# A change to a kernel

A Trainium2 kernel in raw Bass. Each change is traced through the code before it is run; then its result is given, and at the end why.

## The inputs

From the reference program:

~~~python
D_MODEL = 1024
BATCH = 1
SEQ = 128
DEPTH = 2
DEC_BATCH = 1
DEC_SEQ = 512
PAST_LEN = 128
GRID_W = 64
N_EVEN = (DEPTH + 1) // 2
N_ODD = DEPTH // 2
EPS = 1e-6
Q_BLOCK = 128
ROPE_BASE = 10000.0
B_HEADS = 8
B_KV_HEADS = 2
B_HEAD_DIM = 64
A_HEADS = 4
A_QK_DIM = 64
A_V_DIM = 128
A_CHUNK = 64
EVEN_IN = B_HEADS * B_HEAD_DIM + 2 * B_KV_HEADS * B_HEAD_DIM + A_HEADS * (2 * A_QK_DIM + 2 * A_V_DIM) + 4 * A_HEADS
EVEN_MIX = B_HEADS * B_HEAD_DIM + A_HEADS * A_V_DIM
C_HEADS = 8
C_Q_LORA = 384
C_KV_LORA = 256
C_NOPE = 64
C_ROPE = 32
C_V = 64
D_RNN = 512
RG_BLOCKS = 8
RG_BW = D_RNN // RG_BLOCKS
RG_C = 8.0
CONV_W = 4
CONV_LEFT = 2
ODD_IN = C_Q_LORA + C_KV_LORA + C_ROPE + 2 * D_RNN
ODD_MIX = C_HEADS * C_V + D_RNN
N_EXPERTS = 16
EXPERT_FF = 512
EC_CAPACITY = 2
kernel_name = 'hybrid_diffusion_prefix_step'
~~~

The reference program's inputs, by name, type and shape:

~~~text
x_prompt: float32 [1, 128, 1024]
x_sample: float32 [1, 512, 1024]
state_mlstm_C: float32 [1, 1, 2, 4, 64, 128]
state_mlstm_n: float32 [1, 1, 2, 4, 64]
state_mlstm_m: float32 [1, 1, 2, 4]
cache_gqa_k: float32 [1, 1, 128, 2, 64]
cache_gqa_v: float32 [1, 1, 128, 2, 64]
cache_mla_ckv: float32 [1, 1, 128, 256]
cache_mla_krope: float32 [1, 1, 128, 32]
state_rglru_h: float32 [1, 1, 2, 512]
c: float32 [1, 1024]
c_ctx: float32 [1024]
norm1_w: float32 [2, 1024]
norm2_w: float32 [2, 1024]
final_norm_w: float32 [1024]
ada_w: float32 [2, 1024, 6144]
ada_b: float32 [2, 6144]
ev_w_in: float32 [1, 1024, 2320]
ev_w_out: float32 [1, 1024, 1024]
gqa_q_norm: float32 [1, 64]
gqa_k_norm: float32 [1, 64]
mlstm_gate_b: float32 [1, 16]
mlstm_norm_w: float32 [1, 512]
od_w_in: float32 [1, 1024, 1696]
od_w_out: float32 [1, 1024, 1024]
mla_q_norm: float32 [1, 384]
mla_kv_norm: float32 [1, 256]
mla_w_uq: float32 [1, 384, 768]
mla_w_ukv: float32 [1, 256, 1024]
rg_conv_w: float32 [1, 4, 512]
rg_conv_b: float32 [1, 512]
rg_wa: float32 [1, 2, 8, 64, 64]
rg_ba: float32 [1, 2, 512]
rg_wx: float32 [1, 2, 8, 64, 64]
rg_bx: float32 [1, 2, 512]
rg_lambda: float32 [1, 2, 512]
router_w: float32 [2, 1024, 16]
exp_w_gate: float32 [2, 16, 1024, 512]
exp_w_up: float32 [2, 16, 1024, 512]
exp_w_down: float32 [2, 16, 512, 1024]
~~~

## The kernel

This version passes the check below. Parts that the changes do not touch are left out, as marked.

~~~python
import itertools
import math
from contextlib import ExitStack
import concourse.bass as bass
from concourse import mybir
F32 = mybir.dt.float32
F32R = mybir.dt.float32r
U32 = mybir.dt.uint32
I32 = mybir.dt.int32
BF16 = mybir.dt.bfloat16
ALU = mybir.AluOpType
ACT = mybir.ActivationFunctionType
AX = mybir.AxisListType
P = 128
D = 1024
KD = D // P
NS, NP = 512, 128
NT = NS + NP
TILES = NT // P
ST = NS // P
PT = ST
# ... lines 22 to 32 left out
CH, CQL, CKVL, CNOPE, CROPE, CV = 8, 384, 256, 64, 32, 64
CQK = CNOPE + CROPE
DR, RGB, RGW = 512, 8, 64
ODD_IN = CQL + CKVL + CROPE + 2 * DR
ODD_TOK = CQL + CKVL + CROPE
NE, FF = 16, 512
CAPS, CAPP = NS * 2 // NE, NP * 2 // NE
CAP = CAPS + CAPP
FB = FF // P
class Steps:
    def __init__(self, eng, sem):
        self.eng, self.sem, self.n = eng, sem, 0
    def __call__(self, ins):
        self.n += 1
        ins.then_inc(self.sem, 1)
        return self.n
    def wait(self):
        self.eng.wait_ge(self.sem, self.n)
    def link(self, ins):
        self(ins)
        self.wait()
# ... lines 54 to 68 left out
def build(nc, A, O):
    ctx = ExitStack()
    with ctx:
        place = {}
        def sb(name, shape, dt=F32):
            t = ctx.enter_context(nc.sbuf_tensor(name, shape, dt))
            place[name] = nc.sbuf_base - 4 * math.prod(shape[1:])
            return t
# ... lines 77 to 79 left out
        def sem(name):
            in_use.append(nc.alloc_semaphore(name))
            return in_use[-1]
# ... lines 83 to 86 left out
        def dram(name, shape):
            return nc.dram_tensor(name, shape, F32, kind="Internal").ap()
        x_rows = dram("x_rows", [NT, D])
        xm_rows = dram("xm_rows", [NT, D])
        mod_rows = dram("mod_rows", [2, 2, 6 * D])
        ring = sb("ring", [P, 6, 4096])
        xT = sb("xT", [P, KD, NT])
        xr = sb("xr", [P, TILES, D])
        proj = sb("proj", [P, TILES, PROJ_W])
        ident = sb("ident", [P, P])
        small = sb("small", [P, 640])
        hold = sb("hold", [P, 2, D])
        psum = ctx.enter_context(nc.psum_tensor("psum", [P, 8, 512], F32))
        def bank(n, w=512):
            return psum[:, n, 0:w]
# ... lines 102 to 113 left out
        xm = sb("xm", [P, 2, D])
# ... lines 115 to 172 left out
                    own = Steps(dve, s["own"])
# ... lines 174 to 176 left out
                    dve.sem_inc(s["rows"], 1)
# ... lines 178 to 204 left out
        XM = Carve(xm[:, :, :].rearrange("p a b -> p (a b)"))
        tabs, wqk, kc = XM(ST, 2, BD), XM(2, BD), XM(P)
# ... lines 207 to 215 left out
        ML_AT = R2.at
# ... lines 217 to 227 left out
        def values_of(t, lo=0, n=AH):
            return proj[:, t, C_VA + 129 * lo:C_VA + 129 * (lo + n)].rearrange("p (h e) -> p h e", e=AV + 1)
        def front(x_in, w_in):
# ... lines 231 to 241 left out
            UB = 4
            N = NCUT * TILES
# ... lines 244 to 436 left out
                    own = Steps(act, s["aown"])
# ... lines 438 to 514 left out
                    own = Steps(dve, s["own"])
# ... lines 516 to 532 left out
                            dve.tensor_tensor(low[:, k:k + 2, :], raw[:, k:k + 2, :], high[:, k:k + 2, :], ALU.subtract).then_inc(s["wlow"], 1)
# ... lines 534 to 547 left out
                            dve.tensor_scalar(proj[:, t, C_KA:C_KA + 256], src[:, 0:256], AQ ** -0.5, None, ALU.mult).then_inc(s["half"], 1)
# ... lines 549 to 583 left out
                            dve.sem_inc(s["S"], 1)
# ... lines 585 to 671 left out
                            dve.sem_inc(s["rows"], 1)
# ... lines 673 to 682 left out
                        pool.tensor_tensor(xm[:, t % 2, :], xm[:, t % 2, :], shift[t // ST], ALU.add).then_inc(s["xm"], 1)
# ... lines 684 to 700 left out
        def mlstm():
# ... lines 702 to 714 left out
            HA = proj[:, :, C_VA:C_VA + AH * AV]
            OA = proj[:, :, C_OA:C_OA + AH * AV]
# ... lines 717 to 726 left out
            with nc.Block("mlstm") as block:
# ... lines 728 to 860 left out
                def _(dve):
                    own = Steps(dve, s["own"])
# ... lines 863 to 913 left out
                        dve.tensor_reduce(ssq[:, 4 * t:4 * t + 4], sq.rearrange("p (h d) -> p h d", d=AV), AX.X, ALU.add).then_inc(s["ssq"], 1)
# ... lines 915 to 929 left out
                    for t in range(TILES):
                        dve.wait_ge(s["ow"], t + 1)
                        for h in range(AH):
                            sl = slice(h * AV, (h + 1) * AV)
                            ins = dve.scalar_tensor_tensor(out=HA[:, t, sl], in0=HA[:, t, sl], scalar=rs[:, 4 * t + h:4 * t + h + 1], in1=OA[:, t, sl],
# ... lines 935 to 947 left out
        def attention(name, heads, scale, q_of, k_of, v_of, slots, tmp, extra=None):
# ... lines 949 to 953 left out
            units = [(h, t) for h in range(heads) for t in range(TILES)]
            wide = [t < ST for _, t in units]
            N = len(units)
# ... lines 957 to 962 left out
            def rows(u):
# ... lines 964 to 972 left out
            with nc.Block(name) as block:
# ... lines 974 to 978 left out
                def _(pe):
                    def turn(u):
# ... lines 981 to 1025 left out
                    own = Steps(dve, s["own"])
# ... lines 1027 to 1094 left out
        gate = sb("gate", [CAP, NE])
# ... lines 1096 to 1098 left out
        def out_loads(l, w_out, s):
            def issue(sp):
                sp.dma_start(wv, w_out.rearrange("(k p) n -> p k n", p=P)).then_inc(s["w"], 16)
                for t in range(TILES):
                    if l:
                        src = x_rows[t * P:(t + 1) * P, :]
                    else:
                        src = A["x_sample"][0, t * P:(t + 1) * P, :] if t < ST else A["x_prompt"][0]
# ... lines 1107 to 1110 left out
        EXPERT_W = ("exp_w_gate", "exp_w_up", "exp_w_down")
        EXPERT_ORDER = [(0, 0), (1, 0)]
# ... lines 1113 to 1115 left out
        PLACE_OF = {w: m for m, w in enumerate(EXPERT_ORDER)}
        NSLOT, NHIGH, HW = 8, 6, 2048
        SLOT_AT = (4, 5, 2, 3, 0, 1, 6, 7)
# ... lines 1119 to 1121 left out
        wlow = [nc.alloc_sbuf_tensor_at(f"wlow{i}", [P, 4096], F32R, offset=place["ring"] + 4 * 4096 * SLOT_AT[i]) for i in range(NSLOT)]
        def load_weights(sp, l, m, ready):
            n, e = EXPERT_ORDER[m]
            src = A[EXPERT_W[n]][l, e].rearrange("(p k) n -> p (k n)", p=P)
# ... lines 1126 to 1128 left out
        def out_and_route(l, early, ready):
# ... lines 1130 to 1134 left out
            junk = cs(D)
            rw = cs(KD, NE)
            g = cs(512)
            g2 = cs(2, 512)
# ... lines 1139 to 1143 left out
            ssq, rstd, mxs, sums = small[:, 0:5], small[:, 8:13], small[:, 16:21], small[:, 24:29]
# ... lines 1145 to 1147 left out
            with nc.Block(f"out_{l}") as block:
# ... lines 1149 to 1171 left out
                def _(pe):
# ... lines 1173 to 1187 left out
                    def turn(t):
# ... lines 1189 to 1195 left out
                    def logits(t):
                        pe.wait_ge(s["copied"], 2 * t + 2)
                        dst = lg[0][:, t * NE:(t + 1) * NE] if t < ST else lg[1]
# ... lines 1199 to 1228 left out
                    own = Steps(dve, s["own"])
# ... lines 1230 to 1244 left out
                        dve.tensor_tensor(xm[:, t % 2, :], xm[:, t % 2, :], mods[:, t // ST, 0, :], ALU.add).then_inc(s["xm"], 1)
# ... lines 1246 to 1277 left out
                        dve.tensor_tensor(wv_low[:, 2 * q:2 * q + 2, :], wv[:, 2 * q:2 * q + 2, :], wv_high[:, 2 * q:2 * q + 2, :], ALU.subtract).then_inc(s["wlow"], 1)
# ... lines 1279 to 1313 left out
                def _(pool):
# ... lines 1315 to 1318 left out
                    for h in range(2):
                        half = slice(h * 512, (h + 1) * 512)
# ... lines 1321 to 1324 left out
                    pool.tensor_tensor(xm[:, PT % 2, :], xm[:, PT % 2, :], mods[:, 1, 0, :], ALU.add).then_inc(s["xm"], 1)
                @block.scalar
                def _(act):
                    def root(t):
# ... lines 1329 to 1357 left out
                    for h in range(2):
                        act.wait_ge(s["mm"], 2 * PT + h + 1)
                        act.activation(g2[:, h, :], bank((2 * PT + h) % 4), ACT.Copy).then_inc(s["pt"], 1)
                        if h == 0:
                            exponent(0)
                    root(PT)
                    turn_copy(PT)
# ... lines 1365 to 1371 stand in the diff
            xg = cs(2, D)
            hid = cs(FF)
            cr = Carve(proj_r, cs.at)
            xgT = cr(2, KD, CAP)
            high = [cr(HW) for _ in range(2)]
            high += [hold_r, xm_r, xr_r[:, TILES * D - HW:]]
            ye = modrow[:, :, :].rearrange("p a n -> p (a n)")
# ... lines 1379 to 1384 left out
            def low_of(m, h):
                return wlow[m % NSLOT][:, h * HW:(h + 1) * HW]
            with nc.Block(f"experts_{l}") as block:
                @block.sync
                def _(sp):
                    for m in range(6, NSLOT):
# ... lines 1391 to 1404 stand in the diff
                        if e >= 2:
                            pool.wait_ge(s["xT"], 2 * (e - 1))
# ... lines 1407 to 1417 stand in the diff
                    gather(1)
                    for e in range(NE):
                        if e + 2 < NE:
# ... lines 1421 to 1424 left out
                    pool.wait_ge(s["sc"], 16 * NE)
                @block.tensor
                def _(pe):
                    def turn(e):
# ... lines 1429 to 1476 left out
                    for e in range(NE):
# ... lines 1478 to 1481 left out
                        if e + 1 < NE:
                            turn(e + 1)
                        if e:
# ... lines 1485 to 1490 stand in the diff
                        act.wait_ge(ready[m % NSLOT], 16 * (m // NSLOT + 1))
                        for h in range(2):
                            if m >= 3:
                                act.wait_ge(s["mm"] if h else s["half"], m - 2)
                            act.activation(high_of(m, h), raw_of(m, h), ACT.Copy).then_inc(s["high"], 1)
                    def turn_high(e):
                        if e:
                            act.wait_ge(s["mm"], PLACE_OF[1, e - 1] + 1)
# ... lines 1499 to 1511 left out
                    def weigh(e):
                        act.wait_ge(s["mm"], PLACE_OF[2, e] + 1)
                        if e:
                            act.wait_ge(s["sc"], 16 * e)
                        for c in range(2):
                            act.activation(ye[0:CAP, c * 512:(c + 1) * 512], bank(4 + c)[0:CAP, :], ACT.Copy, scale=gate[:, e:e + 1]).then_inc(s["ys"], 1)
# ... lines 1518 to 1520 left out
                    for e in range(NE):
# ... lines 1522 to 1528 left out
                        if e + 1 < NE:
                            weights_high(PLACE_OF[0, e + 1])
                            turn_high(e + 1)
                            weights_high(PLACE_OF[1, e + 1])
# ... lines 1533 to 1539 stand in the diff
                        for h in range(2):
                            dve.wait_ge(s["high"], 2 * m + h + 1)
                            dve.tensor_tensor(low_of(m, h), raw_of(m, h), high_of(m, h), ALU.subtract).then_inc(s["low"], 1)
                    def turn_low(e):
                        for h in range(2):
                            dve.wait_ge(s["xH"], 2 * e + h + 1)
                            dve.tensor_tensor(xgT[:, 1, 4 * h:4 * h + 4, :], bank(h)[:, 0:4 * CAP].rearrange("p (k c) -> p k c", k=4),
                                              xgT[:, 0, 4 * h:4 * h + 4, :], ALU.subtract).then_inc(s["xL"], 1)
# ... lines 1548 to 1557 left out
                    for e in range(NE):
# ... lines 1559 to 1561 left out
                        if e + 1 < NE:
                            weights_low(PLACE_OF[0, e + 1])
                        hidden(e)
                        if e + 1 < NE:
                            turn_low(e + 1)
# ... lines 1567 to 1572 stand in the diff
        XS, XPR = 2, NS + 5
        CW, CP = XPR + NP - XS, XPR - XS
        xp = pc(4, XL)
        xg = pc(4, NT)
# ... lines 1577 to 1581 left out
        wuq = Carve(ringf)(3, CH * CQK)
# ... lines 1583 to 1594 left out
        MLA_TOP = 16896
        Qr = Carve(ringf, MLA_TOP)(TILES, CH * CQK)
        xrc = Carve(xr[:, :, :].rearrange("p a b -> p (a b)"))
# ... lines 1598 to 1634 stand in the diff
                return n + 1 - sum(by_dve[:n + 1])
            def dve_done(n):
                return sum(by_dve[:n + 1])
            def parcol(nm, i):
# ... lines 1639 to 1659 stand in the diff
            plan += [("qt", n) for n in range(2 * TILES)]
            def tc_done(i):
                return 2 + 3 * i
            with nc.Block("odd_front") as block:
                @block.sync
# ... lines 1665 to 1680 stand in the diff
                        for kind, nm in enumerate(("rg_wa", "rg_wx")):
                            for r in range(2):
                                b4 = rgbd.rearrange("p (d w f) n -> p d w f n", d=2, w=2)
                                sp.dma_start(b4[r * 64:r * 64 + 64, d, kind, :, r * 64:r * 64 + 64],
                                             A[nm][0, d].rearrange("(f r) a b -> r a f b", r=2)[r]).then_inc(s["rg"], 16)
# ... lines 1686 to 1700 left out
                    sp.dma_start(O[8][0, 0], po[:, PT, KR0:KR0 + CROPE]).then_inc(s["out"], 16)
# ... lines 1702 to 1705 left out
                    sp.wait_ge(s["out"], 16 * 2)
                    sp.wait_ge(s["outh"], 16 * 2)
# ... lines 1708 to 1719 stand in the diff
                        i = WOF[what]
                        w, w_low = odd_w[i][1:3]
                        if what[0] == "x":
                            lo, width = SPANS[span]
                            st, st_low = ([x[:, k, t * P:(t + 1) * P] for k in range(KD)] for x in (w, w_low))
                            mv, mv_low = [xTh[:, k, lo:lo + width] for k in range(KD)], [xTl[:, lo // P:(lo + width) // P, k, :] for k in range(KD)]
                            pe.wait_ge(s["xlow"], TILES if span else ST)
                        else:
# ... lines 1728 to 1739 stand in the diff
                        mm.then_inc(s["mm"], 1)
                    def gates_of(f):
                        if f == 0:
                            pe.wait_ge(s["rg"], 16 * 8)
                        pe.wait_ge(s["conv"], f + 1)
# ... lines 1745 to 1781 left out
                    def keys_values(n):
# ... lines 1783 to 1789 left out
                        for k in range(2):
                            if n < 8:
                                j, c = n // 2, n % 2
                                lo, w = (0, 512) if c == 0 else (512, 256)
# ... lines 1794 to 1797 left out
                    def turn_query(n):
# ... lines 1799 to 1802 left out
                            pe.wait_ge(s["qtc"], n - 3)
                        for h in range(4):
# ... lines 1805 to 1814 stand in the diff
                        elif what == "gate":
                            gates_of(n)
# ... lines 1817 to 1825 left out
                def _(act):
                    own = Steps(act, s["aown"])
                    def root(t):
                        act.wait_ge(x_in[t], 16)
# ... lines 1830 to 1844 stand in the diff
                        what, t, span = units[n]
                        if by_dve[n]:
                            return
# ... lines 1848 to 1854 stand in the diff
                            width = ODD_CUTS[2][1]
                            dst = po[:, t, 512:ODD_TOK]
                        else:
                            dst = xg[:, t, lo:lo + width]
                        act.activation(dst, bank(n % UB, width), ACT.Copy).then_inc(s["act"], 1)
                    def sigmoids(f):
                        for d in range(2):
                            for kind in range(2):
# ... lines 1863 to 1865 left out
                                dst = (Rt, It)[kind][2 * f + d]
                                bias = parcol(("rg_ba", "rg_bx")[kind], 4 * d + f)
# ... lines 1868 to 1877 left out
                    def keys_values(n):
                        act.wait_ge(s["kvmm"], n + 1)
                        b = n % 4
                        if n < 8:
                            j, c = n // 2, n % 2
                            lo, w = (0, 512) if c == 0 else (512, 256)
                            own(act.activation(kT2[0:64, 2 * j, lo:lo + w], psum[0:64, b, 0:w], ACT.Copy))
                            act.activation(kT2[0:64, 2 * j + 1, lo:lo + w], psum[64:128, b, 0:w], ACT.Copy).then_inc(s["mc"], 1)
                        else:
                            if n == 8:
# ... lines 1888 to 1911 stand in the diff
                            sc = sp_[:, 4 * d + f:4 * d + f + 1]
                            own.link(act.activation(th[n], Rt[n], ACT.Tanh, scale=sc))
                            act.activation(Rt[n], Rt[n], ACT.Exp, scale=sc).then_inc(s["ex"], 1)
                        elif what == "sq":
                            act.wait_ge(s["dve"], dve_done(N - 1))
                            act.wait_ge(s["act"], act_done(PO1_END - 1))
# ... lines 1918 to 1941 left out
                        elif what == "qt":
# ... lines 1943 to 1947 left out
                            act.activation(qT2[0:CQK, 4 * c:4 * c + 4, t * P:(t + 1) * P], psum[0:CQK, 4 + n % 4, :].rearrange("p (h c) -> p h c", h=4),
                                           ACT.Copy).then_inc(s["qtc"], 1)
                @block.vector
                def _(dve):
                    own = Steps(dve, s["own"])
                    def apply(t):
                        dve.wait_ge(s["turned"], t + 1)
# ... lines 1955 to 1989 stand in the diff
                        own.link(dve.tensor_scalar(xc[f], xp[:, f, 0:CW], parcol("rg_conv_w", f), parcol("rg_conv_b", f), ALU.mult, ALU.add))
                        for w in range(1, 4):
                            own.link(dve.scalar_tensor_tensor(out=xc[f], in0=xp[:, f, w:w + CW], scalar=parcol("rg_conv_w", 4 * w + f),
                                                              in1=xc[f], op0=ALU.mult, op1=ALU.add))
                        dve.sem_inc(s["conv"], 1)
                    def norms():
                        dve.wait_ge(s["tabs"], 16 * 4)
# ... lines 1997 to 2010 left out
                    def scan(n):
# ... lines 2012 to 2021 left out
                    def rotate(t):
# ... lines 2023 to 2030 left out
                                own(dve.tensor_tensor(quarters(b3, "h")[:, :, a, u, :], quarters(q3, "h")[:, :, a, 1 - u, :],
                                                      sn[:, a, u, :].unsqueeze(1).to_broadcast([P, CH, 8]), ALU.mult))
# ... lines 2033 to 2048 stand in the diff
                            conv(n)
                        elif what == "tanh":
# ... lines 2051 to 2054 left out
                            dve.scalar_tensor_tensor(out=th[n], in0=tq, scalar=1.0, in1=th[n], op0=ALU.add, op1=ALU.mult).then_inc(s["b"], 1)
# ... lines 2056 to 2083 left out
                        pool.tensor_tensor(xT[:, 4 + f, :], xg[:, f, :], th[2 * f], ALU.mult).then_inc(s["sum"], 1)
        def final_norm():
# ... lines 2086 to 2088 left out
            nw, junk = cs(D), cs(D)
            ssq, rstd = small[:, 0:TILES], small[:, 8:8 + TILES]
            with nc.Block("final_norm") as block:
                @block.sync
                def _(sp):
# ... lines 2094 to 2096 left out
                    for t in range(TILES):
                        sp.wait_ge(s["y"], t + 1)
                        dst = O[1][0, t * P:(t + 1) * P, :] if t < ST else O[0][0]
# ... lines 2100 to 2110 left out
                    own = Steps(dve, s["own"])
# ... lines 2112 to 2129 left out
        def even_values(h, t, j):
# ... lines 2131 to 2133 left out
            return proj[:, (j - 1) if t < ST else PT, C_VB + g * 64:C_VB + g * 64 + 64]
        early = {n: sem("e0_" + n) for n in ("w", "gm", "x")}
        tmp = Carve(ringf, ML_AT)
        slots = [proj[:, :, 0:512], proj[:, :, C_QA:C_QA + 512], tmp(TILES, NS), tmp(TILES, NS)]
        attention("gqa", BH, BD ** -0.5, lambda h, t: qT[64 * (h // 4):64 * (h // 4) + 64, h % 4, t * P:(t + 1) * P],
# ... lines 2139 to 2145 stand in the diff
        early = {n: sem("e1_" + n) for n in ("w", "gm", "x")}
        tmp = Carve(ringf, MLA_TOP)
        slots = SLOT_C + [tmp(TILES, NS), tmp(TILES, NS)]
        attention("mla", CH, CQK ** -0.5, lambda h, t: qT2[0:CQK, h, t * P:(t + 1) * P],
                  lambda h, t: kT2[0:CQK, h, 0:NT] if t < ST else kT2[0:CQK, h, NT:NT + P],
# ... lines 2151 to 2157 stand in the diff
    def rope(half):
        inv = (np.float32(10000.0) ** (-np.arange(half, dtype=np.float32) / np.float32(half))).astype(np.float32)
        t = np.arange(NS)
# ... lines 2161 to 2186 left out
def kernel(**inputs):
# ... lines 2188 to 2191 left out
    arrays, A = {}, {}
    for name, a in [*inputs.items(), *tables().items()]:
        a = np.ascontiguousarray(a)
        arrays[f"in_{name}_dram"] = a
        A[name] = nc.dram_tensor(f"in_{name}_dram", a.shape, mybir.dt.from_np(a.dtype), kind="ExternalInput").ap()
    O = [nc.dram_tensor(f"out_{i}_dram", shape, F32, kind="ExternalOutput").ap() for i, shape in enumerate(OUTS)]
# ... lines 2198 to 2200 left out
~~~

## The check

Each version is built for the chip and then run in the instruction-level simulator with its race detector on. The run must end, and the outputs must be finite and agree with the reference within bounds. A version can fail by a data race, a semaphore race, a deadlock, NaN or inf, wrong values, a read of memory that it has not written, or a refusal by the build. The simulator fills memory that was never written with NaN and refuses most reads of bytes that still belong to an earlier tile.

## Change 1, to the kernel above

~~~diff
--- before.py
+++ after.py
@@ -1365,7 +1365,7 @@
                     exponent(1)
         def experts(l, ready, following):
             s = {n: sem(f"x{l}_{n}") for n in ("g2", "gat0", "gat1", "xT", "xH", "xL", "hs", "hid", "hT", "hH", "hL",
-                                              "ys", "ye", "sc", "high", "low", "half", "mm", "next")}
+                                              "ys", "ye", "sc", "high", "low", "half", "mm", "last")}
             M = len(EXPERT_ORDER)
             cs = Carve(projf)
             g2 = cs(D)
@@ -1391,14 +1391,13 @@
                         load_weights(sp, l, m, ready)
                     for cond, lo, hi in ((0, 0, CAPS), (1, CAPS, CAP)):
                         sp.dma_start(g2[lo:hi, :], mod_rows[l, cond:cond + 1, 5 * D:6 * D].to_broadcast([hi - lo, D])).then_inc(s["g2"], 16)
+                    if following:
+                        following["sync_first"](sp)
                     for m in range(NSLOT, M):
                         sp.wait_ge(s["mm"], m - NSLOT + 1)
                         load_weights(sp, l, m, ready)
-                    for (dst, src), used in zip(following, (M - NSLOT + 1, M - NSLOT + 2, M - NSLOT + 5)):
-                        sp.wait_ge(s["mm"], used)
-                        sp.dma_start(dst, src).then_inc(s["next"], 16)
                     if following:
-                        sp.wait_ge(s["next"], 16 * len(following))
+                        following["sync_last"](sp, s["mm"])
                 @block.gpsimd
                 def _(pool):
                     def gather(e):
@@ -1407,11 +1406,14 @@
                         pool.indirect_dma_start(xg[0:CAP, e % 2, :], None, xm_rows,
                                                 bass.IndirectOffsetOnAxis(ap=idx[:, e:e + 1], axis=0)).then_inc(s[f"gat{e % 2}"], 16)
                     def scatter(e):
-                        pool.wait_ge(s["ys"], 2 * (e + 1))
                         if e == 0:
                             pool.wait_ge(s["g2"], 32)
-                        pool.tensor_tensor(ye[0:CAP, :], ye[0:CAP, :], g2[0:CAP, :], ALU.mult).then_inc(s["ye"], 1)
-                        pool.wait_ge(s["ye"], e + 1)
+                        if e < NE - 1:
+                            pool.wait_ge(s["ys"], 2 * (e + 1))
+                            pool.tensor_tensor(ye[0:CAP, :], ye[0:CAP, :], g2[0:CAP, :], ALU.mult).then_inc(s["ye"], 1)
+                        else:
+                            pool.wait_ge(s["last"], 2)
+                        pool.wait_ge(s["ye"], min(e + 1, NE - 1))
                         pool.indirect_dma_start(x_rows, bass.IndirectOffsetOnAxis(ap=idx[:, e:e + 1], axis=0), ye[0:CAP, :], None,
                                                 compute_op=ALU.add).then_inc(s["sc"], 16)
                     gather(0)
@@ -1485,6 +1487,8 @@
                             down(e - 1)
                     turn_hidden(NE - 1)
                     down(NE - 1)
+                    if following:
+                        following["tensor_last"](pe)
                 @block.scalar
                 def _(act):
                     def weights_high(m):
@@ -1533,7 +1537,8 @@
                     weights_high(PLACE_OF[2, NE - 1])
                     weigh(NE - 2)
                     hidden_high(NE - 1)
-                    weigh(NE - 1)
+                    if following:
+                        following["scalar_last"](act, s["mm"])
                 @block.vector
                 def _(dve):
                     def weights_low(m):
@@ -1567,6 +1572,17 @@
                             weights_low(PLACE_OF[1, e + 1])
                     weights_low(PLACE_OF[2, NE - 1])
                     hidden_low(NE - 1)
+                    if following:
+                        following["vector_before"](dve)
+                    dve.wait_ge(s["mm"], PLACE_OF[2, NE - 1] + 1)
+                    dve.wait_ge(s["g2"], 32)
+                    dve.wait_ge(s["sc"], 16 * (NE - 1))
+                    for c in range(2):
+                        part = slice(c * 512, (c + 1) * 512)
+                        dve.scalar_tensor_tensor(out=ye[0:CAP, part], in0=bank(4 + c)[0:CAP, :], scalar=gate[:, NE - 1:NE], in1=g2[0:CAP, part],
+                                                 op0=ALU.mult, op1=ALU.mult).then_inc(s["last"], 1)
+                    if following:
+                        following["vector_last"](dve)
         pc = Carve(projf)
         po = pc(TILES, ODD_TOK)
         XL = NT + 6
@@ -1598,37 +1614,96 @@
         cqT, ckvT = xrc(3, NT), xrc(2, NT + P)
         xtc = Carve(xT[:, 0:4, :].rearrange("p a b -> p (a b)"))
         ra, rb = xtc(ST, CH * CROPE), xtc(ST, CH * CROPE)
+        ROWS = [("rg_conv_w", 16), ("rg_conv_b", 4), ("rg_ba", 8), ("rg_bx", 8), ("rg_lambda", 8), ("state_rglru_h", 8)]
+        NROW = 5 * KD + sum(c for _, c in ROWS)
+        row_at = dict(zip([nm for nm, _ in ROWS], itertools.accumulate([5 * KD] + [c for _, c in ROWS])))
+        keep = sb("keep", [P, 272])
+        prow, par, sp_ = keep[0:NROW, 0:128], keep[:, 128:128 + NROW], keep[:, 224:232]
+        e_, z_, z2, p_ = (keep[:, 232 + 8 * i:240 + 8 * i] for i in range(4))
         ODD_CUTS = [(ODD_TOK, 512, 4 * 4096, 2 * 4096), (0, 512, 5 * 4096, 3 * 4096), (512, ODD_TOK - 512, 0, 1280), (ODD_TOK + 512, 512, 4 * 4096, 3 * 4096)]
         def odd_weight(i):
             c, n, raw_at, high_at = ODD_CUTS[i]
             return cube(ringf, raw_at, n), cube(ring_r, high_at, n), cube(ring_r, raw_at, n), A["od_w_in"][0, :, c:c + n].rearrange("(k p) n -> p k n", p=P)
         odd_w = [odd_weight(i) for i in range(len(ODD_CUTS))]
+        def odd_ahead():
+            s = {n: sem("n1a_" + n) for n in ("rows", "turnrows", "par", "ab", "q", "own", "aown", "whigh", "w0", "w1", "w2")}
+            def sync_first(sp):
+                for cond in range(2):
+                    sp.dma_start(prow[2 * KD * cond:2 * KD * (cond + 1), :], mod_rows[1, cond, 0:2 * D].rearrange("(k p) -> k p", p=P)).then_inc(s["rows"], 16)
+                sp.dma_start(prow[4 * KD:5 * KD, :], A["norm1_w"][1].rearrange("(k p) -> k p", p=P)).then_inc(s["rows"], 16)
+                for nm, c in ROWS:
+                    a = A[nm]
+                    names = {3: "a b (f p) -> (a b f) p", 2: "a (f p) -> (a f) p", 4: "a b c (f p) -> (a b c f) p"}[len(a.shape)]
+                    sp.dma_start(prow[row_at[nm]:row_at[nm] + c, :], a.rearrange(names, p=P)).then_inc(s["rows"], 16)
+            def sync_last(sp, mm):
+                for i, used in enumerate((41, 42, 45)):
+                    sp.wait_ge(mm, used)
+                    sp.dma_start(odd_w[i][0], odd_w[i][3]).then_inc(s[f"w{i}"], 16)
+            def tensor_last(pe):
+                pe.wait_ge(s["rows"], 16 * 9)
+                pe.transpose(bank(7)[:, 0:NROW], prow, ident[0:NROW, 0:NROW]).then_inc(s["turnrows"], 1)
+            def scalar_last(act, mm):
+                own = Steps(act, s["aown"])
+                for i, free in enumerate((43, 44, 45)):
+                    act.wait_ge(s[f"w{i}"], 16)
+                    act.wait_ge(mm, free)
+                    for k in range(0, KD, 2):
+                        act.activation(odd_w[i][1][:, k:k + 2, :], odd_w[i][0][:, k:k + 2, :], ACT.Copy).then_inc(s["whigh"], 1)
+                act.wait_ge(s["par"], 1)
+                own.link(act.activation(e_, par[:, row_at["rg_lambda"]:row_at["rg_lambda"] + 8], ACT.Abs))
+                act.activation(e_, e_, ACT.Exp, scale=-1.0).then_inc(s["ab"], 1)
+            def low(dve, i):
+                raw, high, lo = odd_w[i][0:3]
+                for k in range(0, KD, 2):
+                    dve.wait_ge(s["whigh"], 4 * i + k // 2 + 1)
+                    dve.tensor_tensor(lo[:, k:k + 2, :], raw[:, k:k + 2, :], high[:, k:k + 2, :], ALU.subtract)
+            def vector_before(dve):
+                low(dve, 0)
+            def vector_last(dve):
+                low(dve, 1)
+                low(dve, 2)
+                own = Steps(dve, s["own"])
+                dve.wait_ge(s["turnrows"], 1)
+                dve.tensor_copy(par, bank(7)[:, 0:NROW]).then_inc(s["par"], 1)
+                dve.wait_ge(s["par"], 1)
+                for c in range(2):
+                    scale = par[:, 2 * KD * c + KD:2 * KD * (c + 1)]
+                    own(dve.scalar_tensor_tensor(out=scale, in0=scale, scalar=1.0, in1=par[:, 4 * KD:5 * KD], op0=ALU.add, op1=ALU.mult))
+                dve.wait_ge(s["ab"], 1)
+                own.link(dve.tensor_scalar(z_, e_, 2.0, None, ALU.add))
+                own.link(dve.reciprocal(z_, z_))
+                own.link(dve.tensor_tensor(z_, z_, e_, ALU.mult))
+                own.link(dve.tensor_tensor(z2, z_, z_, ALU.mult))
+                own.link(dve.tensor_scalar(p_, z2, 1.0 / 17, None, ALU.mult))
+                for k in range(15, 1, -2):
+                    own.link(dve.scalar_tensor_tensor(out=p_, in0=p_, scalar=1.0 / k, in1=z2, op0=ALU.add, op1=ALU.mult))
+                own.link(dve.scalar_tensor_tensor(out=p_, in0=p_, scalar=1.0, in1=z_, op0=ALU.add, op1=ALU.mult))
+                own.link(dve.tensor_scalar(z2, par[:, row_at["rg_lambda"]:row_at["rg_lambda"] + 8], -1.0, 0.0, ALU.mult, ALU.max))
+                own.link(dve.scalar_tensor_tensor(out=p_, in0=p_, scalar=2.0, in1=z2, op0=ALU.mult, op1=ALU.add))
+                dve.tensor_scalar(sp_, p_, -8.0, None, ALU.mult).then_inc(s["q"], 1)
+            return {"sync_first": sync_first, "sync_last": sync_last, "tensor_last": tensor_last, "scalar_last": scalar_last,
+                    "vector_before": vector_before, "vector_last": vector_last}
         def odd_front():
-            s = {n: sem("n1_" + n) for n in ("rows", "turnrows", "par", "ab", "q", "zero", "rg", "tabs", "wxg", "ck", "kvw", "wuq", "whigh", "wlow",
-                                             "ssq", "root", "recip", "xs", "turned", "tmp", "xhigh", "xlow", "mm", "act", "dve", "own", "aown",
+            s = {n: sem("n1_" + n) for n in ("zero", "rg", "tabs", "wxg", "ck", "kvw", "wuq", "whigh", "wlow", "diag", "tmpa",
+                                             "ssq", "root", "recip", "turned", "tmp", "xhigh", "xlow", "mm", "act", "dve", "own", "aown",
                                              "conv", "gmm", "sg", "y", "ex", "b", "sqrt", "h", "sum", "gelu", "fin", "cend",
                                              "sq", "root2", "norm", "t", "tc", "qmm", "qc", "q2", "kvmm", "mc", "qt", "qtc", "krd", "out", "outh")}
             x_in = [sem(f"n1_x{t}") for t in range(TILES)]
             ssq, rstd = small[:, 0:TILES], small[:, 8:8 + TILES]
             ssq2, rs2 = small[:, 16:26], small[:, 32:42]
-            par = small[:, 48:140]
-            sp_ = small[:, 144:152]
-            e_, z_, z2, p_ = (small[:, 152 + 8 * i:160 + 8 * i] for i in range(4))
             cend = small[:, 184:192]
-            ROWS = [("rg_conv_w", 16), ("rg_conv_b", 4), ("rg_ba", 8), ("rg_bx", 8), ("rg_lambda", 8), ("state_rglru_h", 8)]
-            NROW = 5 * KD + sum(c for _, c in ROWS)
-            row_at = dict(zip([nm for nm, _ in ROWS], itertools.accumulate([5 * KD] + [c for _, c in ROWS])))
-            prow = small[0:NROW, 192:320]
+            diag = small[:, 320:576].rearrange("p (a c) -> p a c", a=2)
             krot = small[:, 320:320 + 2 * ST * CROPE].rearrange("p (a t d) -> p a t d", a=2, t=ST)
             KR0 = CQL + CKVL
             junk = psum[:, 2:4, :].rearrange("p a n -> p (a n)")
             UB = 4
             SPANS = ((0, NS), (NS, NP))
-            units = [("xp", f, sp_n) for f, sp_n in ((0, 0), (1, 0), (0, 1), (1, 1), (2, 0), (2, 1), (3, 0), (3, 1))]
-            units += [("po0", t, 0) for t in range(TILES)] + [("po1", t, 0) for t in range(TILES)]
+            units = [("po0", t, 0) for t in range(ST)]
+            units += [("xp", f, sp_n) for f, sp_n in ((0, 0), (1, 0), (0, 1), (1, 1), (2, 0), (2, 1), (3, 0), (3, 1))]
+            units += [("po0", PT, 0)] + [("po1", t, 0) for t in range(TILES)]
             units += [("xg", f, sp_n) for f in range(4) for sp_n in range(2)]
             N = len(units)
-            XP_END, PO0_END, PO1_END = 8, 13, 18
+            XP_END, PO0_END, PO1_END = 12, 13, 18
             WOF = {"xp": 0, "po0": 1, "po1": 2, "xg": 3}
             by_dve = [1 if what == "po0" else 0 for what, _, _ in units]
             def act_done(n):
@@ -1639,21 +1714,20 @@
                 return par[:, row_at[nm] + i:row_at[nm] + i + 1]
             def quarters(x, lead):
                 return x.rearrange(f"p {lead} (a u i) -> p {lead} a u i", a=2, u=2)
-            plan = [("params", 0), ("split", 0), ("xs", 0), ("xs", 1), ("turn", 0), ("apply", 0)]
+            plan = [("xs", 0), ("xs", 1), ("turn", 0), ("apply", 0)]
             for t in range(1, TILES):
                 if t + 1 < TILES:
                     plan.append(("xs", t + 1))
-                plan += [("turn", t), ("apply", t)]
-            plan += [("split", 1), ("unit", 0), ("unit", 1), ("unit", 2), ("conv", 0), ("split", 2), ("unit", 3), ("conv", 1),
-                     ("unit", 4), ("unit", 5), ("conv", 2), ("unit", 6), ("unit", 7), ("conv", 3)]
-            for t in range(TILES):
-                plan.append(("unit", XP_END + t))
-                if t < 4:
-                    plan.append(("gate", t))
-            plan += [("split", 3), ("unit", 13), ("tanh", 0), ("unit", 14), ("tanh", 1), ("unit", 15), ("tanh", 2), ("unit", 16), ("tanh", 3),
-                     ("unit", 17), ("tanh", 4), ("sq", 0), ("tanh", 5), ("unit", 18), ("unit", 19), ("tanh", 6), ("tanh", 7), ("root2", 0),
-                     ("scan", 0), ("scan", 1), ("unit", 20), ("unit", 21), ("scan", 2), ("scan", 3), ("unit", 22), ("unit", 23), ("scan", 4), ("scan", 5),
-                     ("unit", 24), ("unit", 25), ("scan", 6), ("scan", 7),
+                plan += [("turn", t), ("unit", t - 1), ("apply", t)]
+                if t > 1:
+                    plan.append(("evict", t - 2))
+            plan += [("evict", 3), ("unit", 4), ("unit", 5), ("evict", 4), ("unit", 6), ("evict", 5), ("evict", 6), ("conv", 0), ("unit", 7), ("evict", 7), ("conv", 1),
+                     ("unit", 8), ("evict", 8), ("unit", 9), ("evict", 9), ("conv", 2), ("unit", 10), ("evict", 10), ("unit", 11), ("evict", 11), ("conv", 3),
+                     ("unit", 12), ("evict", 12), ("gate", 0), ("unit", 13), ("evict", 13), ("gate", 1), ("unit", 14), ("evict", 14), ("gate", 2), ("split", 3),
+                     ("unit", 15), ("evict", 15), ("gate", 3), ("unit", 16), ("evict", 16), ("unit", 17), ("evict", 17), ("tanh", 0), ("tanh", 1), ("unit", 18),
+                     ("tanh", 2), ("tanh", 3), ("evict", 18), ("unit", 19), ("evict", 19), ("tanh", 4), ("sq", 0), ("unit", 20), ("evict", 20), ("tanh", 5), ("unit", 21), ("evict", 21),
+                     ("tanh", 6), ("tanh", 7), ("root2", 0), ("scan", 0), ("scan", 1), ("unit", 22), ("evict", 22), ("unit", 23), ("evict", 23),
+                     ("scan", 2), ("scan", 3), ("scan", 4), ("scan", 5), ("unit", 24), ("evict", 24), ("unit", 25), ("evict", 25), ("scan", 6), ("scan", 7),
                      ("pt", 0), ("pt", 1), ("pt", 2), ("uq", 0), ("uq", 1), ("pt", 3), ("uq", 2), ("uq", 3), ("gelu", 0), ("pt", 4), ("uq", 4), ("uq", 5), ("pt", 5)]
             plan += [("uq", n) for n in range(6, 2 * TILES)]
             plan += [("kv", n) for n in range(8 + TILES + 1)]
@@ -1665,16 +1739,7 @@
                 def _(sp):
                     def row(t):
                         sp.dma_start(xr[:, t, :], x_rows[t * P:(t + 1) * P, :]).then_inc(x_in[t], 16)
-                    row(0)
-                    for cond in range(2):
-                        sp.dma_start(prow[2 * KD * cond:2 * KD * (cond + 1), :], mod_rows[1, cond, 0:2 * D].rearrange("(k p) -> k p", p=P)).then_inc(s["rows"], 16)
-                    row(1)
-                    sp.dma_start(prow[4 * KD:5 * KD, :], A["norm1_w"][1].rearrange("(k p) -> k p", p=P)).then_inc(s["rows"], 16)
-                    for nm, c in ROWS:
-                        a = A[nm]
-                        names = {3: "a b (f p) -> (a b f) p", 2: "a (f p) -> (a f) p", 4: "a b c (f p) -> (a b c f) p"}[len(a.shape)]
-                        sp.dma_start(prow[row_at[nm]:row_at[nm] + c, :], a.rearrange(names, p=P)).then_inc(s["rows"], 16)
-                    for t in range(2, TILES):
+                    for t in range(TILES):
                         row(t)
                     sp.wait_ge(s["zero"], 1)
                     for d in range(2):
@@ -1708,12 +1773,12 @@
                 @block.tensor
                 def _(pe):
                     def turn(n):
-                        pe.wait_ge(s["xs"], n + 1)
+                        pe.wait_ge(s["diag"], n + 1)
                         if n >= 2:
                             pe.wait_ge(s["tmp"], n - 1)
-                        for h in range(2):
-                            for k in range(4):
-                                mm = pe.transpose(bank(4 + 2 * (n % 2) + h)[:, k * P:(k + 1) * P], xr[:, n, (4 * h + k) * P:(4 * h + k + 1) * P], ident[:, :])
+                            pe.wait_ge(s["tmpa"], n - 1)
+                        for k in range(KD):
+                            mm = pe.matmul(bank(4 + 2 * (n % 2) + k // 4)[:, (k % 4) * P:(k % 4 + 1) * P], xr[:, n, k * P:(k + 1) * P], diag[:, n % 2, :], start=True, stop=True)
                         mm.then_inc(s["turned"], 1)
                     def unit(n):
                         what, t, span = units[n]
@@ -1728,12 +1793,13 @@
                             width = ODD_CUTS[i][1]
                             st, st_low = [xTh[:, k, t * P:(t + 1) * P] for k in range(KD)], [xTl[:, t, k, :] for k in range(KD)]
                             mv, mv_low = ([x[:, k, :] for k in range(KD)] for x in (w, w_low))
+                            pe.wait_ge(s["xlow"], t + 1)
                         if n >= UB:
                             pe.wait_ge(s["act"], act_done(n - UB))
                             pe.wait_ge(s["dve"], dve_done(n - UB))
                         for k in range(KD):
-                            if k % 2 == 0:
-                                pe.wait_ge(s["wlow"], 4 * i + k // 2 + 1)
+                            if i == 3 and k % 2 == 0:
+                                pe.wait_ge(s["wlow"], k // 2 + 1)
                             pe.matmul(bank(n % UB, width), st[k], mv[k], start=(k == 0), stop=False)
                             pe.matmul(bank(n % UB, width), st[k], mv_low[k], start=False, stop=False)
                             mm = pe.matmul(bank(n % UB, width), st_low[k], mv[k], start=False, stop=(k == KD - 1))
@@ -1805,10 +1871,7 @@
                             mm = pe.transpose(psum[0:CQK, 4 + n % 4, h * P:(h + 1) * P], Qr[:, t, (4 * c + h) * CQK:(4 * c + h + 1) * CQK], ident[:, :])
                         mm.then_inc(s["qt"], 1)
                     for what, n in plan:
-                        if what == "params":
-                            pe.wait_ge(s["rows"], 16 * 9)
-                            pe.transpose(bank(0)[:, 0:NROW], prow, ident[0:NROW, 0:NROW]).then_inc(s["turnrows"], 1)
-                        elif what == "turn":
+                        if what == "turn":
                             turn(n)
                         elif what == "unit":
                             unit(n)
@@ -1830,15 +1893,10 @@
                         act.activation(junk, xr[:, t, :], ACT.Square, accum_out=ssq[:, t:t + 1]).then_inc(s["ssq"], 1)
                         act.wait_ge(s["ssq"], t + 1)
                         act.activation(rstd[:, t:t + 1], ssq[:, t:t + 1], ACT.Sqrt, scale=1.0 / D, bias=EPS).then_inc(s["root"], 1)
-                        act.wait_ge(s["recip"], t + 1)
-                        act.activation(xr[:, t, :], xr[:, t, :], ACT.Copy, scale=rstd[:, t:t + 1]).then_inc(s["xs"], 1)
                     def weights_high(i):
                         raw, high = odd_w[i][0:2]
-                        if i == 2:
-                            act.wait_ge(s["rows"], 16 * 9)
-                        elif i == 3:
-                            act.wait_ge(s["wxg"], 16)
-                            act.wait_ge(s["mm"], PO0_END)
+                        act.wait_ge(s["wxg"], 16)
+                        act.wait_ge(s["mm"], PO0_END)
                         for k in range(0, KD, 2):
                             act.activation(high[:, k:k + 2, :], raw[:, k:k + 2, :], ACT.Copy).then_inc(s["whigh"], 1)
                     def evict(n):
@@ -1848,7 +1906,7 @@
                         act.wait_ge(s["mm"], n + 1)
                         lo, width = SPANS[span]
                         if what == "xp":
-                            if n == 0:
+                            if n == 4:
                                 act.wait_ge(s["zero"], 4)
                             dst = xp[:, t, XPR:XPR + width] if span else xp[:, t, XS:XS + width]
                         elif what == "po1":
@@ -1888,24 +1946,28 @@
                                 act.wait_ge(s["h"], 16)
                             act.activation(v2[n - 8], bank(b), ACT.Copy).then_inc(s["mc"], 1)
                     for what, n in plan:
-                        if what == "params":
-                            act.wait_ge(s["par"], 1)
-                            own.link(act.activation(e_, par[:, row_at["rg_lambda"]:row_at["rg_lambda"] + 8], ACT.Abs))
-                            act.activation(e_, e_, ACT.Exp, scale=-1.0).then_inc(s["ab"], 1)
-                        elif what == "split":
+                        if what == "split":
                             weights_high(n)
                         elif what == "xs":
                             root(n)
                         elif what == "apply":
+                            act.wait_ge(s["turned"], n + 1)
+                            if n >= 2:
+                                act.wait_ge(s["xlow"], n - 1)
+                            c = 2 * KD * (n // ST)
+                            for k in range(4, KD):
+                                ins = act.activation(xm[:, n % 2, k * P:(k + 1) * P], bank(5 + 2 * (n % 2))[:, (k - 4) * P:(k - 3) * P], ACT.Identity,
+                                                     scale=par[:, c + KD + k:c + KD + k + 1], bias=par[:, c + k:c + k + 1])
+                            ins.then_inc(s["tmpa"], 1)
                             act.wait_ge(s["tmp"], n + 1)
+                            act.wait_ge(s["tmpa"], n + 1)
                             act.activation(xTh[:, :, n * P:(n + 1) * P], xm[:, n % 2, :].rearrange("p (k c) -> p k c", k=KD), ACT.Copy).then_inc(s["xhigh"], 1)
-                        elif what == "unit":
+                        elif what == "evict":
                             evict(n)
                         elif what == "gate":
                             sigmoids(n)
                         elif what == "tanh":
                             if n == 0:
-                                act.wait_ge(s["q"], 1)
                                 act.wait_ge(s["sg"], 16)
                                 own.wait()
                             d, f = n % 2, n // 2
@@ -1955,35 +2017,16 @@
                         if t >= 2:
                             dve.wait_ge(s["xlow"], t - 1)
                         c = 2 * KD * (t // ST)
-                        for k in range(KD):
-                            ins = dve.tensor_scalar(xm[:, t % 2, k * P:(k + 1) * P], bank(4 + 2 * (t % 2) + k // 4)[:, (k % 4) * P:(k % 4 + 1) * P],
+                        for k in range(4):
+                            ins = dve.tensor_scalar(xm[:, t % 2, k * P:(k + 1) * P], bank(4 + 2 * (t % 2))[:, k * P:(k + 1) * P],
                                                     par[:, c + KD + k:c + KD + k + 1], par[:, c + k:c + k + 1], ALU.mult, ALU.add)
                         ins.then_inc(s["tmp"], 1)
                         dve.wait_ge(s["xhigh"], t + 1)
                         dve.tensor_tensor(xTl[:, t], xm[:, t % 2, :].rearrange("p (k c) -> p k c", k=KD), xTh[:, :, t * P:(t + 1) * P], ALU.subtract).then_inc(s["xlow"], 1)
-                    def params():
-                        dve.wait_ge(s["turnrows"], 1)
-                        dve.tensor_copy(par, bank(0)[:, 0:NROW]).then_inc(s["par"], 1)
-                        dve.wait_ge(s["par"], 1)
-                        for c in range(2):
-                            scale = par[:, 2 * KD * c + KD:2 * KD * (c + 1)]
-                            own(dve.scalar_tensor_tensor(out=scale, in0=scale, scalar=1.0, in1=par[:, 4 * KD:5 * KD], op0=ALU.add, op1=ALU.mult))
-                        dve.wait_ge(s["ab"], 1)
-                        own.link(dve.tensor_scalar(z_, e_, 2.0, None, ALU.add))
-                        own.link(dve.reciprocal(z_, z_))
-                        own.link(dve.tensor_tensor(z_, z_, e_, ALU.mult))
-                        own.link(dve.tensor_tensor(z2, z_, z_, ALU.mult))
-                        own.link(dve.tensor_scalar(p_, z2, 1.0 / 17, None, ALU.mult))
-                        for k in range(15, 1, -2):
-                            own.link(dve.scalar_tensor_tensor(out=p_, in0=p_, scalar=1.0 / k, in1=z2, op0=ALU.add, op1=ALU.mult))
-                        own.link(dve.scalar_tensor_tensor(out=p_, in0=p_, scalar=1.0, in1=z_, op0=ALU.add, op1=ALU.mult))
-                        own.link(dve.tensor_scalar(z2, par[:, row_at["rg_lambda"]:row_at["rg_lambda"] + 8], -1.0, 0.0, ALU.mult, ALU.max))
-                        own.link(dve.scalar_tensor_tensor(out=p_, in0=p_, scalar=2.0, in1=z2, op0=ALU.mult, op1=ALU.add))
-                        dve.tensor_scalar(sp_, p_, -8.0, None, ALU.mult).then_inc(s["q"], 1)
                     def weights_low(i):
                         raw, high, low = odd_w[i][0:3]
                         for k in range(0, KD, 2):
-                            dve.wait_ge(s["whigh"], 4 * i + k // 2 + 1)
+                            dve.wait_ge(s["whigh"], k // 2 + 1)
                             dve.tensor_tensor(low[:, k:k + 2, :], raw[:, k:k + 2, :], high[:, k:k + 2, :], ALU.subtract).then_inc(s["wlow"], 1)
                     def conv(f):
                         dve.wait_ge(s["act"], (3, 4, 6, 8)[f])
@@ -2033,16 +2076,18 @@
                         own.wait()
                         dve.tensor_tensor(q3, a3, b3, ALU.add).then_inc(s["q2"], 1)
                     for what, n in plan:
-                        if what == "params":
-                            params()
-                        elif what == "split":
+                        if what == "split":
                             weights_low(n)
                         elif what == "xs":
                             dve.wait_ge(s["root"], n + 1)
                             dve.reciprocal(rstd[:, n:n + 1], rstd[:, n:n + 1]).then_inc(s["recip"], 1)
+                            if n >= 2:
+                                dve.wait_ge(s["turned"], n - 1)
+                            dve.wait_ge(s["recip"], n + 1)
+                            dve.tensor_scalar(diag[:, n % 2, :], ident[:, :], rstd[:, n:n + 1], None, ALU.mult).then_inc(s["diag"], 1)
                         elif what == "apply":
                             apply(n)
-                        elif what == "unit" and by_dve[n]:
+                        elif what == "evict" and by_dve[n]:
                             dve.wait_ge(s["mm"], n + 1)
                             dve.tensor_copy(po[:, units[n][1], 0:512], bank(n % UB)).then_inc(s["dve"], 1)
                         elif what == "conv":
@@ -2139,7 +2184,7 @@
                   even_keys, even_values, slots, tmp, extra={"sync": out_loads(0, A["ev_w_out"][0], early)})
         ready = expert_semaphores(0)
         out_and_route(0, early, ready)
-        experts(0, ready, [(odd_w[i][0], odd_w[i][3]) for i in range(3)])
+        experts(0, ready, odd_ahead())
         clear_semaphores()
         odd_front()
         clear_semaphores()
@@ -2151,7 +2196,7 @@
                   lambda h, t, j: v2[j if t < ST else TILES][:, h * CV:(h + 1) * CV], slots, tmp, extra={"sync": out_loads(1, A["od_w_out"][0], early)})
         ready = expert_semaphores(1)
         out_and_route(1, early, ready)
-        experts(1, ready, [])
+        experts(1, ready, None)
         final_norm()
 def tables():
     import numpy as np
~~~

### Trace

**1. Hunks in order.**
- a. `experts` semaphores: "next" becomes "last".
- b. Sync: `sync_first` after the `g2` loads; `sync_last(sp, s["mm"])` replaces the loop and the wait on "next".
- c. `scatter`: for e = 15 the Pool multiply goes; it waits "last" ≥ 2 and "ye" ≥ 15.
- d. PE tail: `tensor_last`, a transpose into bank 7.
- e. ACT tail: `weigh(NE - 1)` replaced by `scalar_last`.
- f. DVE tail: `vector_before`, two `scalar_tensor_tensor` from banks 4, 5 into `ye`, `vector_last`.
- g. New tensor `keep` [128, 272] holds `prow`, `par`, `sp_`, `e_`..`p_`; `odd_ahead` with its own semaphores.
- h. `odd_front`: new "diag", "tmpa"; `diag = small[:, 320:576]`; units reordered; plan gains "evict".
- i. Sync: parameter loads removed.
- j. PE `turn` is a matmul with `diag`; `unit` waits "xlow"; "wlow" only for i = 3.
- k. ACT: in-place scale of `xr` removed; half of `apply` moved here (banks 5, 7).
- l. DVE: `apply` keeps k 0..3; `params` removed; builds `diag`.
- m. Callers.

**2. Expert tail counts.** M = 48, and "mm" rises once per weight. The old thresholds `M - NSLOT + 1, +2, +5` are 41, 42, 45, equal to the new constants. Weight m sits in ring row `SLOT_AT[m % 8]`: m = 40 row 4, 41 row 5, 42 row 2, 43 row 3, 44 row 0. Raw targets are rows 4, 5, 0, free at mm 41, 42, 45. High targets are row 2 (free at 43), row 3 (44), and row 0 from offset 1280 (45), matching `(43, 44, 45)`. Cut 2 is 8 × 160 = 1280 wide, so raw and high do not overlap. All 48 expert loads are issued before `sync_last`, and m = 45..47 use slots 5, 6, 7.

**3. `low` overwrites raw in place.** It waits `whigh ≥ 4i + k//2 + 1`, values 1..12, after the ACT copy that read those two k rows. That copy followed `w{i} ≥ 16`, so the DMA has landed. The subtractions carry no increment; their readers lie in the next block, and the old weight prefetch relied on the block end too. The removed wait on "next" is replaced by ACT's waits on w0..w2.

**4. Deadlock in the tail?** `low(dve, 0)` needs whigh 4, which needs ACT past `hidden_high(15)`, w0 and mm ≥ 43. None needs later DVE work: `down(15)` depends on `weights_low` and `hidden_low(15)`, both issued earlier. ACT then waits "par", which DVE gives after whigh 12 and "turnrows"; DVE waits "ab" after "par". The chain is acyclic. "rows" counts 2 + 1 + 6 = 9 DMAs, 144.

**5. Last expert on DVE.** It waits mm ≥ `PLACE_OF[2, 15] + 1`, g2 ≥ 32, sc ≥ 240, so the scatter of expert 14 has finished reading `ye`. One PSUM tensor input and an SBUF pointer scalar are legal. Pool waits "last" ≥ 2, and "ye" reaches 15 from e = 0..14. "ys" stops at 30; whether a hidden PE wait needs more is not printed, and `down(15)` can need only `weigh(14)`.

**6. Bank 7.** `tensor_last` writes bank 7 after `down(15)` with only the "rows" wait. Printed uses in `experts` are banks 0, 1, 4, 5. The lines giving the other banks are left out. If `turn_hidden` used bank 7, `down(15)` consumes `hidden_high` and `hidden_low` results, so those readers finish before it. The Trainium skill, "PSUM — Partial Sum Buffer", states that matmuls start and complete in program order. The DVE copy waits "turnrows".

**7. `keep` layout and space.** NROW = 40 + 52 = 92; `par` is columns 128..220, `sp_` 224..232, temporaries up to 264, below 272. Growth is 1088 bytes per partition; the total cannot be formed because `PROJ_W` and other tensors are left out. `mod_rows[1]` is read earlier than before; its writer is not printed.

**8. `diag`.** DVE order is xs0, xs1, apply0, xs2, apply1, and so on. xs2 rewrites `diag[:, 0]` after turned ≥ 1, which `turn(0)` gives on its last matmul. PE waits diag ≥ n + 1. The product gives out[d, j] = x[j, d] · rstd[j], the same value as before. Each matmul has `start=True` on its own 128 columns and nothing accumulates, so cleared bits do no harm. `krot` shares columns 320..576; its writer is not printed, but it follows the po1 units, which follow all turns on PE.

**9. Split `apply`.** ACT reads bank 5 or 7, DVE bank 4 or 6: no shared bank. `turn(n)` waits tmp and tmpa ≥ n − 1 before reuse. ACT writes `xm[:, n % 2, 512:]` after xlow ≥ n − 1. The `xTh` copy waits tmp and tmpa ≥ n + 1, and DVE's subtraction waits "xhigh", which covers ACT's half. No cycle: `turn(1)` needs diag 2, issued before apply0.

**10. Unit and eviction counts.** `by_dve` is 1 for n = 0..3 and 12. For unit 4, `act_done(0)` = 0 and `dve_done(0)` = 1, given by ("evict", 0) placed at t = 2. xp evictions n = 4..11 give act 1..8. conv(0) needs units 4 and 6, count 3; then 4, 6, 8, matching `(3, 4, 6, 8)`. Unit 4 waits xlow ≥ 4, unit 6 xlow ≥ 5. Split 3 writes rows 4 and 3 after mm ≥ 13; whigh and wlow now count 1..4. `dve_done(N - 1)` = 5 and `act_done(17)` = 13 still hold.

**11. Does `junk` meet the units?** `junk = psum[:, 2:4, :]` is written by `root(t)` on ACT. Units now start inside the turn loop, in bank `n % 4`. The last root is ("xs", 4), placed at t = 3. PE order: turn0, turn1, unit0, turn2, unit1, turn3, unit2, turn4, unit3. Unit 2 writes bank 2 and waits xlow ≥ 3; n < UB, so no other wait. xlow 3 comes from DVE apply(2), which waits xhigh ≥ 3, from ACT apply(2). ACT order is root0, root1, apply0, root2, apply1, root3, apply2, root4, apply3. So root4 follows apply2 and is not covered by xlow ≥ 3.

**12. Any other edge?** turn3 waits diag ≥ 4 (root3), tmp ≥ 2, tmpa ≥ 2. None passes through root4, which raises "ssq" to 5 and leads to diag 5, waited by turn4, after unit 2. root4's Square waits only `x_in[4]`. The Square writing banks 2 and 3 and unit 2's 24 accumulating matmuls into bank 2 are therefore unordered, and both are released by apply(2) at about the same time. The Trainium skill, "PSUM — Partial Sum Buffer", says two engines on one bank and quadrant collide. Unit 3 (bank 3) follows turn4 and is safe. Previously unit 0 waited xlow ≥ 4, whose xhigh 4 came after root4.

**13. Weighing.** Steps 2 to 10 close on printed lines, apart from SBUF space and hidden writers. Step 12 is a missing edge on every schedule: ACT's write of `junk` in `root(4)` against PE's writes of bank 2 in `unit(2)`. The race detector should report it before wrong values can show. The forecast is a data race.

Verdict before the run: it fails with a data race (chance of passing: 6 in 100).

### Result

The version failed with a data race.

~~~text
PsumBankConflict: PSUM bank conflict (core 0): PE WRITE(psum) and the earlier Activation WRITE(psum) both use PSUM bank 2, partitions 0-31, and nothing orders them: the earlier instruction is Activation instruction #511 and engine PE is only synchronized with Activation instructions through #510.
Prior Instruction I-8433 : ACT Activation wait:S[n1_x4]>=16 out=[dt.float32@psum_set+1024:[[4096, 128], [1, 1024]], dt.float32@small_set+4:[[640, 128], [1, 1]]] in=[dt.float32@xr_set+4096:[[5120, 128], [1, 1024]], 0, 1, 0] func=ActivationFunctionType.Square  update:S[n1_ssq]++1
Current Instruction I-7461 :  PE Matmult wait:S[n1_xlow]>=3 out=[dt.float32@psum_set+1024:[[4096, 128], [1, 512]]] in=[dt.float32r@ring_rounded_49_set+12288:[[24576, 128], [1, 512]], dt.float32r@xT_rounded_50_set+256:[[5120, 128], [1, 128]]] start_tensor_calc=True stop_tensor_calc=False tile_size=(128, 128) tile_position=(0, 0) 
~~~

## Trying a fix

Steps 11 and 12 found it: Activation's Square #511, I-8433, is root(4) into `junk`; PE's I-7461 is unit(2) into bank 2 behind `n1_xlow` >= 3. Synchronization reaches only #510. PE must count the fifth `n1_ssq`; unit(3) then follows in PE order.

~~~diff
--- before.py
+++ after.py
@@ -1795,4 +1795,6 @@
                             mv, mv_low = ([x[:, k, :] for k in range(KD)] for x in (w, w_low))
                             pe.wait_ge(s["xlow"], t + 1)
+                            if n == 2:
+                                pe.wait_ge(s["ssq"], TILES)
                         if n >= UB:
                             pe.wait_ge(s["act"], act_done(n - UB))
~~~

The fifth "ssq" increment is carried by the Square of root(4), so unit(2) starts after the last write of `junk`. No cycle arises: root(4) needs x_in[4] and apply(2), and apply(2) needs only turn(2), which PE issued before unit(2). The remaining risk is a second fault behind this one, in the left-out lines that use the reordered units; SBUF space for `keep` is settled, since the run got past the build. A pass is likely. Chance of passing: 80 in 100.

The patched version passed the check.

The run confirms that the order of the fifth "ssq" before `unit(2)` was the one thing the check missed; the patched version was not run on a chip. The patch cures the fault and gives up the overlap of `unit(2)` with `root(4)`. Moving `("unit", 2)` to between `("turn", 4)` and `("unit", 3)` would also do, by turn(4)'s wait on diag ≥ 5 (not run). The forecast's "needs only turn(2)" is false: ACT's apply(2) also waits `s["tmp"], n + 1` and xlow ≥ 1. Neither depends on `unit(2)`, so there is still no cycle. Its "last write of `junk`" holds for the printed lines alone: the body of ACT's "sq" branch, which runs later, is mostly left out.

## Why change 1 failed

The accesses of two engines to one PSUM bank and quadrant must be ordered, one way or the other, reads included, even where what is written is thrown away. The Trainium skill, "PSUM — Partial Sum Buffer", states that two engines on one bank and quadrant at once raise an error on trn2, so on a chip an overlap of the two would end the run with that error and could leave wrong data in the bank (not run). Before the change, every unit stood behind turn(4) on PE, whose wait on xs ≥ 5 came after root(4), and the first unit's xlow ≥ 4 gave that order too.

The trace in hindsight. Steps 11 and 12 decided it: they ran the PE and ACT orders and named the pair that the message reports.

Several steps rested on left-out lines: step 2 on the order of weights and one "mm" increment each, step 5 on PE's waits on "ys", step 6 on the banks used in `experts`, step 7 on the space total and the writer of `mod_rows[1]`, step 8 on the writer of `krot`. Step 13 was therefore false in saying that steps 2 to 10 close on printed lines apart from SBUF space and hidden writers: the order of weights, the "mm" increments and PE's waits on "ys" are neither. The patched version keeps all those lines, so the build has room and the simulator reports nothing there. The trace named no second fault, and the run showed none.

To carry over. When a plan moves matmuls earlier, list every access of another engine to their PSUM banks, reads and discarded outputs such as `junk` included, and check that the waits order each of them before or after the matmuls.
